# Timing of the K weight tile's preparation in the hand-placed schedule of the first phase

A Trainium2 kernel in Tile, reviewed for correctness before it was run.

## The reference

~~~python
import math
import jax, jax.numpy as jnp
from jax import lax
import numpy as np
D_MODEL = 1024
BATCH = 1
SEQ = 4096
DEPTH = 1
D_MIX = D_MODEL
D_ATTN = D_MIX // 2
D_POOL = D_MIX - D_ATTN
HEAD_DIM = 64
N_Q_HEADS = D_ATTN // HEAD_DIM
N_KV_HEADS = 2
Q_PER_KV = N_Q_HEADS // N_KV_HEADS
D_KV = N_KV_HEADS * HEAD_DIM
WINDOW = 128
BLOCK = 128
N_BUCKETS = 32
MAX_DISTANCE = 128
POOL_WINDOWS = (2, 4, 8, 16)
N_POOL_GROUPS = len(POOL_WINDOWS)
POOL_GROUP = D_POOL // N_POOL_GROUPS
D_IN = 2 * D_ATTN + 2 * D_KV + 2 * D_POOL
EPS = 1e-6
NEG = -1e30
kernel_name = "hymba_bidir_swa_pool_hybrid"
def rmsnorm(x, g):
    xf = x.astype(jnp.float32)
    y = xf * lax.rsqrt(jnp.mean(xf * xf, axis=-1, keepdims=True) + EPS)
    return (y * g.astype(jnp.float32)).astype(x.dtype)
def t5_bucket(rel):
    nb = N_BUCKETS // 2
    max_exact = nb // 2
    ret = jnp.where(rel > 0, nb, 0)
    n = jnp.abs(rel)
    nf = jnp.maximum(n, 1).astype(jnp.float32)
    large = max_exact + (jnp.log(nf / max_exact) / math.log(MAX_DISTANCE / max_exact)
                         * (nb - max_exact)).astype(jnp.int32)
    large = jnp.minimum(large, nb - 1)
    return ret + jnp.where(n < max_exact, n, large)
def banded_attention(q, k, v, rel_bias, sink):
    B, S = q.shape[0], q.shape[1]
    nb = S // BLOCK
    qb = q.reshape(B, nb, BLOCK, N_KV_HEADS, Q_PER_KV, HEAD_DIM)
    pad = ((0, 0), (BLOCK, BLOCK), (0, 0), (0, 0))
    kp = jnp.pad(k, pad).reshape(B, nb + 2, BLOCK, N_KV_HEADS, HEAD_DIM)
    vp = jnp.pad(v, pad).reshape(B, nb + 2, BLOCK, N_KV_HEADS, HEAD_DIM)
    kw = jnp.concatenate([kp[:, :-2], kp[:, 1:-1], kp[:, 2:]], axis=2)
    vw = jnp.concatenate([vp[:, :-2], vp[:, 1:-1], vp[:, 2:]], axis=2)
    scale = HEAD_DIM ** -0.5
    s = jnp.einsum('bnqkgd,bnskd->bnkgqs', qb, kw).astype(jnp.float32) * scale
    qi = jnp.arange(BLOCK)[:, None]
    kj = jnp.arange(3 * BLOCK)[None, :]
    rel = (kj - BLOCK) - qi
    bias = rel_bias.astype(jnp.float32)[t5_bucket(rel)]
    bias = jnp.transpose(bias, (2, 0, 1)).reshape(N_KV_HEADS, Q_PER_KV, BLOCK, 3 * BLOCK)
    key_pos = jnp.arange(nb)[:, None] * BLOCK - BLOCK + jnp.arange(3 * BLOCK)[None, :]
    valid = (jnp.abs(rel) <= WINDOW)[None] & ((key_pos >= 0) & (key_pos < S))[:, None, :]
    s = jnp.where(valid[None, :, None, None], s + bias[None, None], NEG)
    sk = sink.astype(jnp.float32).reshape(1, 1, N_KV_HEADS, Q_PER_KV, 1, 1)
    m = jnp.maximum(jnp.max(s, axis=-1, keepdims=True), sk)
    p = jnp.exp(s - m)
    p = p / (jnp.sum(p, axis=-1, keepdims=True) + jnp.exp(sk - m))
    o = jnp.einsum('bnkgqs,bnskd->bnqkgd', p.astype(v.dtype), vw)
    return o.reshape(B, S, N_Q_HEADS * HEAD_DIM)
def multiscale_pool(u, pool_w, pool_scale):
    B, S, _ = u.shape
    uf = u.astype(jnp.float32)
    c = jnp.concatenate([jnp.zeros((B, 1, D_POOL), jnp.float32), jnp.cumsum(uf, axis=1)], axis=1)
    t = jnp.arange(S)
    outs = []
    for gi, w in enumerate(POOL_WINDOWS):
        left = w // 2
        right = w - 1 - left
        lo = jnp.maximum(t - left, 0)
        hi = jnp.minimum(t + right + 1, S)
        sl = slice(gi * POOL_GROUP, (gi + 1) * POOL_GROUP)
        cg = c[..., sl]
        mean = (cg[:, hi] - cg[:, lo]) / (hi - lo).astype(jnp.float32)[None, :, None]
        outs.append(mean - uf[..., sl])
    y = jnp.stack(outs, axis=2)
    y = jnp.einsum('bsgc,gcd->bsgd', y, pool_w.astype(jnp.float32)).reshape(B, S, D_POOL)
    return (y * pool_scale.astype(jnp.float32)).astype(u.dtype)
def setup_inputs(seed: int = 0) -> dict:
    key = jax.random.key(seed)
    ks = jax.random.split(key, 10)
    f32 = jnp.float32
    x = jax.random.normal(ks[0], (BATCH, SEQ, D_MODEL), f32)
    pre_norm_g = 1.0 + 0.05 * jax.random.normal(ks[1], (DEPTH, D_MODEL), f32)
    w_in = jax.random.normal(ks[2], (DEPTH, D_MODEL, D_IN), f32) * D_MODEL ** -0.5
    rel_bias = 0.5 * jax.random.normal(ks[3], (N_BUCKETS, N_Q_HEADS), f32)
    attn_sink = 0.5 * jax.random.normal(ks[4], (DEPTH, N_Q_HEADS), f32)
    pool_w = jax.random.normal(ks[5], (DEPTH, N_POOL_GROUPS, POOL_GROUP, POOL_GROUP), f32) * POOL_GROUP ** -0.5
    pool_scale = 1.0 + 0.1 * jax.random.normal(ks[6], (DEPTH, D_POOL), f32)
    w_out = jax.random.normal(ks[7], (DEPTH, D_MIX, D_MODEL), f32) * D_MIX ** -0.5
    post_norm_g = 1.0 + 0.05 * jax.random.normal(ks[8], (DEPTH, D_MODEL), f32)
    return {"x": x, "pre_norm_g": pre_norm_g, "w_in": w_in, "rel_bias": rel_bias,
            "attn_sink": attn_sink, "pool_w": pool_w, "pool_scale": pool_scale,
            "w_out": w_out, "post_norm_g": post_norm_g}
def reference(x, pre_norm_g, w_in, rel_bias, attn_sink, pool_w, pool_scale, w_out, post_norm_g):
    B, S, _ = x.shape
    splits = [D_ATTN, D_ATTN + D_KV, D_ATTN + 2 * D_KV,
              2 * D_ATTN + 2 * D_KV, 2 * D_ATTN + 2 * D_KV + D_POOL]
    for l in range(DEPTH):
        h = rmsnorm(x, pre_norm_g[l])
        proj = jnp.einsum('bsd,de->bse', h, w_in[l])
        q, k, v, g_a, u_p, g_p = jnp.split(proj, splits, axis=-1)
        q = q.reshape(B, S, N_Q_HEADS, HEAD_DIM)
        k = k.reshape(B, S, N_KV_HEADS, HEAD_DIM)
        v = v.reshape(B, S, N_KV_HEADS, HEAD_DIM)
        a = banded_attention(q, k, v, rel_bias, attn_sink[l]) * jax.nn.silu(g_a)
        p = multiscale_pool(u_p, pool_w[l], pool_scale[l]) * jax.nn.silu(g_p)
        mixed = jnp.einsum('bse,ed->bsd', jnp.concatenate([a, p], axis=-1), w_out[l])
        x = x + rmsnorm(mixed, post_norm_g[l])
    return x
_drawn_inputs = setup_inputs
def setup_inputs(seed=0):
    import zlib
    import numpy as np
    out = dict(_drawn_inputs(seed))
    spreads = {}
    factors = {'attn_sink': 8.0}
    for name, (base, spread) in spreads.items():
        noise = np.random.default_rng([zlib.crc32(name.encode()), seed]).standard_normal(out[name].shape)
        drawn = base * np.exp(spread * noise) if base else spread * noise
        out[name] = __import__('jax').numpy.asarray(drawn.astype(out[name].dtype))
    for name, factor in factors.items():
        out[name] = (out[name] * factor).astype(out[name].dtype)
    return out
~~~

## The kernel before

This version passed the check below.

Parts that the change does not touch are left out, as marked.

~~~python
from contextlib import ExitStack
import numpy as np
import concourse.bass as bass
import concourse.tile as tile
from concourse import mybir
from concourse._compat import with_exitstack
F32 = mybir.dt.float32
F16 = mybir.dt.float16
BF16 = mybir.dt.bfloat16
I32 = mybir.dt.int32
AF = mybir.ActivationFunctionType
ALU = mybir.AluOpType
PSUM = bass.MemoryType.PSUM
DRAM = bass.MemoryType.DRAM
P = 128
S = 4096
D = 1024
KT = D // P
T = 512
NM = S // T
NB = S // P
BPM = T // P
NH = 8
PT_BUFS = 3
PN_BUFS = 2
QR = 32
NK = 2 * P + QR
W_BUFS = 6
EPS = 1e-6
NEG = -1e30
NF = 4 * P
FR = 32
A_GP, A_GA, A_U = 0, 4, 8
B_K, B_V, B_Q = 0, 1, 2
SB = 12
O11, O12, O21, O22, OT1, OT2, OT4, OT3 = range(8)
HK = KT // 2
UT = 2 * P
NU = S // UT
H_SCALE = 2.0**9
HALF = 2 * P
X_SQ = 1.0 / (D**0.5 * H_SCALE)
W_SCALE = 2.0**14
QKV_EVAC = 2.0**-13
UP_EVAC = 2.0**-35
GA_SCALE = 2.0**-35
P_SCALE = 2.0**14
@with_exitstack
def hybrid_layer(ctx: ExitStack, tc, io, out):
    nc = tc.nc
    ctx.enter_context(nc.allow_low_precision("float16 pairs that carry a float32"))
    const = ctx.enter_context(tc.tile_pool(name="const", bufs=1))
    comm = ctx.enter_context(tc.tile_pool(name="comm", bufs=2))
    dram = ctx.enter_context(tc.tile_pool(name="dram", bufs=1, space=DRAM))
    gemm = ctx.enter_context(tc.tile_pool(name="gemm", bufs=1, space=PSUM))
    banks = [0]
    def bank(name):
        banks[0] += 1
        return gemm.tile([P, T], F32, name=name, tag=f"acc{banks[0] % 3}")
    g_pre = const.tile([P, KT], F32, name="g_pre")
    nc.sync.dma_start(g_pre, io["g_pre"])
    mhalf = const.tile([P, 1], F32, name="mhalf")
    nc.vector.memset(mhalf, -0.5)
    raw = const.tile([P, W_BUFS, D], F32, name="raw")
    ybig = const.tile([P, 4, D], F32, name="ybig")
    xt = const.tile([P, 3, 2, 2, HK, HALF], F16, name="xt")
# ... lines 67 to 74 left out
    sc = const.tile([P, 18], F32, name="sc")
    isc = const.tile([P, 18], F32, name="isc")
    cg = const.tile([P, 8], F32, name="cg")
    usc = const.tile([P, 4], F32, name="usc")
    cga = const.tile([P, 2], F32, name="cga")
    invc = const.tile([P, NH], F32, name="invc")
    negc = const.tile([P, NH], F32, name="negc")
    nsink = const.tile([P, NH], F32, name="nsink")
    rowsc = const.tile([P, KT], F32, name="rowsc")
    sigma = const.tile([P, 1], F32, name="sigma")
    epss = const.tile([P, 1], F32, name="epss")
    psc = const.tile([P, 4], F32, name="psc")
    f_row = dram.tile([NH, 512], F32, name="f_row")
    f_scr = dram.tile([NH, FR + 1, NF], F32, name="f_scr")
    x_scr = dram.tile([NU, P, 2, 2, HK, HALF], F16, name="x_scr")
    rs_scr = dram.tile([NM, T], F32, name="rs_scr")
    yp_scr = dram.tile([NB, P, 4, P], F32, name="yp_scr")
    ga_scr = dram.tile([NB, P, 4, P], F32, name="ga_scr")
    w_scr = dram.tile([8, P, 2, HK, 512], F16, name="w_scr")
    wb_scr = dram.tile([2, P, 2, D], F16, name="wb_scr")
    wq_scr = dram.tile([8, P, 2, 2, 512], F16, name="wq_scr")
    y_scr = dram.tile([NM, 2, P, 2, 2, HK, HALF], F16, name="y_scr")
    def scale_pow(dst, n2, floor, top, op=ALU.add):
        m2 = comm.tile([P, 1], F32, name="m2", tag="m2")
        nc.vector.tensor_reduce(out=m2, in_=n2, axis=mybir.AxisListType.X, op=op)
        m3 = comm.tile([P, 1], F32, name="m3", tag="m3")
# ... lines 101 to 103 left out
        m4 = comm.tile([P, 1], F32, name="m4", tag="m4")
# ... lines 105 to 117 left out
    with ExitStack() as actx:
        pa = actx.enter_context(tc.tile_pool(name="pa", bufs=2))
        pa1 = actx.enter_context(tc.tile_pool(name="pa1", bufs=1))
        psa = actx.enter_context(tc.tile_pool(name="psa", bufs=2, space=PSUM))
        ones16 = pa1.tile([P, P], BF16, name="ones16")
        nc.vector.memset(ones16, 1.0)
        ones32 = pa1.tile([P, P], F32, name="ones32")
        nc.vector.memset(ones32, 1.0)
        wa = pa1.tile([P, 3, 2, 7 * HK, HALF], F16, name="wa")
        cbig = pa1.tile([P, 8, T], F32, name="cbig")
        edge = pa1.tile([P, 4, 16], F32, name="edge")
        pw = pa1.tile([P, 4, P], F32, name="pw")
        wsq = pa1.tile([P, 18], F32, name="wsq")
        osq = pa1.tile([P, KT], F32, name="osq")
# ... lines 132 to 134 left out
        E = mybir.EngineType
# ... lines 136 to 140 left out
        def first_use():
            nc.scalar.activation(pa1.tile([P, 1], F32, name="dummya"), mhalf, AF.Silu)
        def x_load(b):
            nc.sync.dma_start(ybig[:, b], io["x"][b * P : (b + 1) * P, :])
        def x_square(b, eng=None, src=None):
            junk = pa.tile([P, D], BF16, name=f"jk{b}", tag="sq")
            m, i = divmod(b, BPM)
            if i == 0:
                rs_t[m] = pa.tile([P, 2, BPM], F32, name=f"ssq{m}", tag="ssq")
# ... lines 150 to 188 left out
        XB, WB, YB = (2, 1, 0), (0, 2, 1), (1, 0, 2)
# ... lines 190 to 195 left out
        PLACE = {
# ... lines 197 to 199 left out
        def x_nat(b):
            xn_t[b] = pa.tile([P, D], F32, name=f"xn{b}", tag="xn")
# ... lines 202 to 206 left out
        def rs_spread(m):
            rb_t[m] = pa1.tile([P, T], F32, name=f"rb{m}", tag="rb")
# ... lines 209 to 249 left out
        gg = pa.tile([P, KT, P], BF16, name="gg", tag="yt")
# ... lines 251 to 291 left out
        def u_prod(j, half):
            wt = raw_of(("u", j))
            pp = psa.tile([P, 4, P], F32, name=f"wup{j}_{half}", tag="wup", bufs=3)
# ... lines 295 to 308 left out
        def w_square_raw(si):
            t = pa.tile([P, 2, T], F32, name=f"sq{si}", tag="gp", bufs=3)
# ... lines 311 to 314 left out
        def w_norm_raw(si, of):
            first = of not in n2_t
            if first:
                n2_t[of] = psa.tile([P, 2, P], F32, name=f"n2_{of}", tag="n2")
# ... lines 319 to 324 left out
        def w_square(si):
            junk = pa.tile([P, D], BF16, name=f"wj{si}", tag="sq")
            nc.scalar.activation(junk, raw_of(si), AF.Square, accum_out=wsq[:, si : si + 1])
        def norm_prod(name, rhs):
            n2_t[name] = psa.tile([P, KT], F32, name=f"n2_{name}", tag="n2")[:, : rhs.shape[1]]
# ... lines 330 to 468 left out
        def row_load():
            row_t["b"] = pa1.tile([32, NH], F32, name="rbias")
            nc.sync.dma_start(row_t["b"], io["rel_bias"])
            row_t["o"] = pa.tile([32, 512], F32, name="onehot", tag="yt")
            nc.sync.dma_start(row_t["o"], io["onehot"])
        def row_prod():
            row_t["p"] = psa.tile([NH, 512], F32, name="fp", tag="wup", bufs=3)
            nc.tensor.matmul(row_t["p"], row_t["b"], row_t["o"], start=True, stop=True)
        def row_keep():
            row_t["s"] = pa.tile([NH, 512], F32, name="fs", tag="yt")
# ... lines 479 to 486 left out
        def small_loads():
            row_t["sk"] = pa1.tile([P, NH], F32, name="sk")
# ... lines 489 to 492 left out
            row_t["m"] = pa1.tile([P, 3 * P], F32, name="mask")
# ... lines 494 to 508 left out
        def bias_scales():
# ... lines 510 to 512 left out
            for h in range(NH):
                q = SB + B_Q + h % 4
                nc.vector.tensor_tensor(
                    out=invc[:, h : h + 1], in0=sc[:, q : q + 1],
                    in1=sc[:, SB + B_K : SB + B_K + 1], op=ALU.mult,
                )
                nc.vector.tensor_tensor(
                    out=negc[:, h : h + 1], in0=isc[:, q : q + 1],
                    in1=isc[:, SB + B_K : SB + B_K + 1], op=ALU.mult,
                )
            nc.vector.tensor_scalar(
# ... lines 524 to 534 left out
        def out_scales():
            nc.vector.tensor_tensor(
                out=rowsc[:, 0:4], in0=cga[:, 1:2].to_broadcast([P, 4]),
                in1=isc[:, SB + B_V : SB + B_V + 1].to_broadcast([P, 4]), op=ALU.mult,
            )
            nc.vector.tensor_tensor(
# ... lines 541 to 552 left out
        def out_square(k):
            junk = pa.tile([P, D], BF16, name=f"oj{k}", tag="sq")
# ... lines 555 to 618 left out
        def u_tile(m, n):
            if (m, n) not in u_t:
                u_t[m, n] = pa.tile([P, 2, T + 16], F32, name=f"u{m}_{n}", tag="u", bufs=3)
            return u_t[m, n]
        def g_tile(m, n):
            if (m, n) not in g_t:
                g_t[m, n] = pa.tile([P, 2, T], F32, name=f"gp{m}_{n}", tag="gp", bufs=3)
            return g_t[m, n]
        def ga_tile(*key):
            if key not in s_t:
                s_t[key] = pa.tile(
# ... lines 630 to 660 left out
        def pool_tile(m, j):
# ... lines 662 to 665 left out
            for lv in range(j + 1):
                n -= 1 << lv
                nxt = pa.tile([P, T + 16], F32, name=f"ws{m}_{j}_{lv}", tag="ws")
# ... lines 669 to 683 left out
            if m == NM - 1 and j > 1:
                t = pa.tile([P, D], F32, name=f"yt{m}_{j}", tag="xn")[:, :T]
            else:
                t = pa.tile([P, T], F32, name=f"yt{m}_{j}", tag="yt")
# ... lines 688 to 713 left out
        def warm_up():
            junk = psa.tile([P, 512], F32, name="warm", tag="wup", bufs=3)
# ... lines 716 to 762 left out
        QU, QP, QG = 2, 0, 1
        STEPS = (
# ... lines 765 to 768 left out
        def product(m, op, q):
            name, slot, what = STEPS[op]
            if what == "p1":
                acc_t[m, q, "a"] = gemm.tile([P, 2, HALF], F32, name=f"ch{m}_{q}", tag=f"acc{q}")
            elif what == "c11":
                acc_t[m, q, "b"] = psa.tile(
                    [P, 2, HALF], F32, name=f"pb{m}_{q}", tag="wup", bufs=3
                )
            elif what == "c22":
                acc_t[m, q, "a"] = gemm.tile([P, 2, HALF], F32, name=f"cl{m}_{q}", tag=f"acc{q}")
# ... lines 779 to 825 left out
        def plain_ga(m, n, h):
            ga_bank[n, h] = acc = (
                psa.tile([P, 2, HALF], F32, name=f"pg{n}{h}", tag="wup", bufs=3) if n
                else gemm.tile([P, 2, HALF], F32, name=f"pg{n}{h}", tag=f"acc{QG}")
# ... lines 830 to 882 left out
        SLOT = 5.2
        PT = 2.62
        OP = 3 * PT
        MACRO = 7 * OP
# ... lines 887 to 915 left out
        due(4.0, row_load)
        due(11.7, row_prod)
        due(11.8, warm_up)
        due(21.0, row_keep)
        due(30.0, row_store)
        for t, si, i in (
            (16.3, 0, 0), (17.7, 0, 1), (19.0, 2, 0), (20.4, 2, 1), (21.7, 0, 2), (23.0, 2, 2),
            (24.4, 0, 3), (25.7, 2, 3),
        ):
            due(t, mm_block, si, i)
        after0(0, 25.7)
        after0(2, 27.0)
        c_free[:] = []
        def c_free_all():
            c_free[:] = range(4)
        due(21.5, c_free_all)
        def pair_split(s1, t):
            due(t, pair_norm, s1)
            due(t + 0.4, pair_scale, s1)
            due(t + 1.1, pair_scaled, s1)
            for i, si in enumerate((s1, s1 + 2)):
                due(t + 1.4 + 1.2 * i, w_high, si)
                due(t + 2.6 + 1.3 * i, w_low, si)
            if s1 < A_U:
                due(t + 5.3, pair_gate, s1)
        def t_first(s1, t):
            due(t, t_sums, s1)
            for i in (0, 1):
                due(t + 2.8 + 0.7 * i, t_high, s1, i)
                due(t + 3.5 + 0.7 * i, t_low, s1, i)
        def t_last(s1, t):
            for i in (3, 2):
                due(t + 0.7 * (3 - i), t_high, s1, i)
                due(t + 0.7 + 0.7 * (3 - i), t_low, s1, i)
        def both(j, t, d=1.9):
            for i in range(2):
                for half in range(2):
                    due(t + d * i, u_prod, j + 2 * i, half)
                    due(t + 1.1 + 0.9 * half + d * i, u_fold, j + 2 * i, half)
        def tile0(si, t):
            due(t, mm, si)
            after0(si, t + SLOT)
            return t + SLOT
        due(20.9, w_fold, 1)
        due(22.2, w_square, 1)
        due(22.2, w_fold, 3)
        due(23.5, w_square, 3)
        pair_split(1, 25.0)
        for half in range(2):
            due(27.1, u_prod, 0, half)
            due(30.5 + 0.7 * half, u_fold, 0, half)
        t = tile0(1, 29.3)
        t_first(0, 31.9)
        due(32.0, w_square, 8)
        for half in range(2):
            due(t, u_prod, 2, half)
            due(t + 1.9 + 0.7 * half, u_fold, 2, half)
        due(34.7, u_load, 1)
        due(36.4, u_load, 3)
        due(38.0, w_square, 10)
        t = tile0(3, t + 1.9)
        t_last(0, 38.0)
        due(37.9, w_fold, 4)
        due(t + 1.3, w_square, 4)
        due(t + 4.4, w_fold, 6)
        due(t + 5.7, w_square, 6)
        pair_split(8, t)
        both(1, t + 0.4)
        due(t + 4.2, w_square, 9)
        due(t + 6.1, w_square, 11)
        t = tile0(8, t + 4.2)
        t_first(1, t - 1.5)
        due(28.0, w_load_c, 4, 2)
        due(29.0, w_load_c, 6, 3)
        pair_split(9, t - 0.1)
        t = tile0(10, t)
        t_last(1, t + 1.5)
        t = tile0(9, t)
        t_first(8, t - 1.5)
        due(t + 2.5, w_fold, 5)
        due(t + 3.8, w_square, 5)
        due(t - 1.0, w_load, 5, io["w_a"][5])
        due(t + 3.0, w_load, 7, io["w_a"][7])
        pair_split(4, t - 0.1)
        t = tile0(11, t)
        t_last(8, t + 4.0)
        due(t + 0.5, w_fold, 7)
        due(t + 1.8, w_square, 7)
        t = tile0(4, t)
        pair_split(5, t - 0.1)
        t = tile0(6, t)
        t_first(9, t + 5.5)
        t_last(9, t + 10.0)
        t = tile0(5, t)
        t1 = t = tile0(7, t)
        due(t1 - 45.0, edge_load)
        due(t1 - 10.0, x_store, 0, 0)
        due(t1 - 9.0, x_store, 0, 1)
        def x_loads(m, *ts):
            for i, (a, b) in enumerate(ts):
                due(a, x_nat, m * BPM + i)
                due(b, x_nat_square, m * BPM + i)
            due(ts[-1][1] + 1.3, x_scale, m, 0, BPM)
            due(ts[-1][1] + 3.3, rs_row, m)
        x_loads(1, (27.0, 33.0), (28.0, 35.0), (36.0, 42.0), (37.0, 44.0))
        due(t1 - 16.0, rs_spread, 1)
        for i in range(4):
            due(t1 - 26.0 + 0.2 * i, y_load, 1, i)
            due(t1 - 10.5 + 1.3 * i, y_scale, 1, i)
        cast(1, "A11", t1 - 6.0)
        cast(1, "A12", t1 - 4.7)
        due(t1 + 1.0, x_store, 1, 0)
        cast(1, "A22", t1 + 0.2)
        cast(1, "A21", t1 + 1.4)
        due(t1 + 6.0, x_store, 1, 1)
        for i, name in enumerate(("S1", "S3", "S2", "S4")):
            due(t1 + 4.0 + 1.25 * i, x_sum, name)
        cast(1, "S2", t1 + 9.0)
        cast(1, "S1", t1 + 10.2)
        x_loads(2, (t1 - 20, t1 - 8), (t1 - 18, t1 + 4), (t1 - 6, t1 + 6), (t1 + 6, t1 + 13))
        due(t1 + 27.0, rs_spread, 2)
        for i, n, h in ((0, 0, 0), (1, 1, 0), (2, 0, 1), (3, 1, 1)):
            due(t1 + 5.24 * i, plain_ga, 1, n, h)
            due(t1 + 5.24 * i + 5.4, plain_gates, 1, n, h)
            due(t1 + 5.24 * i + 6.9, ga_store, 1, n, h)
        t_first(4, t1 + 14.3)
        t_last(4, t1 + 18.5)
        t_first(5, t1 + 19.5)
        t_last(5, t1 + 24.0)
        def macro_x(m, t, op, s21, s4, s3, ys):
            cast(m, "S4", s4)
            cast(m, "S3", s3)
            if m > 1:
                cast(m, "S2", t + 8.7)
                cast(m, "S1", t + 9.7)
            if m + 1 == NM:
                return
            due(s21, y_load, m + 1, 0)
            due(s21 + 0.1, y_load, m + 1, 3)
            due(s3 + 1.6, y_load, m + 1, 1)
            due(s3 + 1.7, y_load, m + 1, 2)
            for y, d in zip((0, 3, 1, 2), ys):
                due(d, y_scale, m + 1, y)
            cast(m + 1, "A11", op(4) + 0.8)
            cast(m + 1, "A12", op(4) + 3.9)
            due(op(4) + 7.0, x_store, m + 1, 0)
            late = 0.1 if m == 1 else 1.9
            cast(m + 1, "A22", op(6) + late)
            cast(m + 1, "A21", op(6) + late + 1.1)
            due(op(6) + 6.0, x_store, m + 1, 1)
            for i, name in enumerate(("S1", "S3", "S2", "S4")):
                due(T0[m + 1] - (0.8 if m == 1 else 2.86) + 1.25 * i, x_sum, name)
        def x_ahead(m, t, spread=50.0):
            if m < NM:
                x_loads(m, (t + 3, t + 11.8), (t + 4, t + 12.9), (t + 14, t + 41.0), (t + 15, t + 42.1))
                due(t + spread, rs_spread, m)
        T0 = [0.0, t1] + [t1 + 21.0 + 14 * PT + MACRO * i for i in range(NM - 1)]
        def at_(m, t, fn, *args):
            due(T0[m] + t, fn, *args)
        def wb_tile(j, m, g, q, n, h):
            si = SB + j
            at_(m, g - 12.0, w_load, si, io["w_b"][j])
            at_(m, g, w_fold_act, si, 0)
            at_(m, g + 2.6, w_fold_act, si, 1)
            at_(m, q, w_square, si)
            at_(m, n, w_norm, si)
            at_(m, n + 0.5, w_scale, si)
            at_(m, n + 1.2, w_scaled, si)
            at_(m, h, wb_high, j)
            at_(m, h + 1.2, wb_low, j)
            at_(m, h + 3.2, wb_store, j)
        def wo_rows(k, m, first=6.0):
            at_(m, -10.0, wo_load, k)
            at_(m, -9.9, wo_load, HK + k)
            at_(m, 3.4, wo_scale, k)
            at_(m, 4.5, wo_scale, HK + k)
            at_(m, first - 0.3, wo_sum1, k)
            for o, h in ((O11, first), (O21, 15.1), (OT1, 24.4), (OT4, 27.0)):
                at_(m, h, wo_high, k, o)
                at_(m, h + 1.2, wo_low, k, o)
                at_(m, h + 3.2, wo_store, k, o)
            at_(m, 25.7, wo_sum2, k)
        def load_x_first(u):
            nc.sync.dma_start(xt[:, 1 + u], x_scr[u])
        def q_pair(c, m, d, sums, *parts):
            s1, s2 = Q1 + c, Q1 + c + 2
            at_(m, d - 9.0, w_load, s1, io["w_b"][B_Q + c])
            at_(m, d - 8.9, w_load, s2, io["w_b"][B_Q + c + 2])
            for t, si, part in ((3.4, s1, 0), (6.0, s1, 1), (8.6, s2, 0), (11.2, s2, 1)):
                at_(m, d + t, w_fold_act, si, part)
            at_(m, d + 15.0, w_square, s1)
            at_(m, d + 17.0, w_square, s2)
            at_(m, d + 22.0, pair_norm, s1)
            at_(m, d + 22.5, pair_scale, s1)
            at_(m, d + 23.2, pair_scaled, s1)
            at_(*sums, q_sums, c)
            for g, (mm, h) in enumerate(parts):
                at_(mm, h, q_high, c, g)
                at_(mm, h + 1.2, q_low, c, g)
                at_(mm, h + 3.2, q_store, c, g)
        for j, m in ((B_V, 1), (B_K, 5)):
            wb_tile(j, m, 27.0, 37.9, 39.5, 43.3)
        q_pair(0, 2, 0.0, (3, 2.0), (2, 24.4), (2, 27.0), (3, 5.4), (3, 6.6))
        q_pair(1, 3, 5.0, (4, 1.5), (3, 29.4), (3, 32.0), (4, 4.2), (4, 5.4))
        at_(1, 30.0, small_loads)
        at_(1, 41.0, gate_scale)
        at_(1, 41.4, out_scales)
        for k, (m, a, b) in enumerate((
            (1, 46.0, 59.0), (1, 58.0, 71.0), (1, 70.0, 77.5), (2, 20.5, 33.3), (2, 34.0, 46.4),
            (3, 1.2, 12.2), (3, 19.0, 30.0), (3, 21.0, 34.5),
        )):
            at_(m, a, out_load, k)
            at_(m, b, out_square, k)
        at_(3, 39.5, out_norm)
        at_(3, 40.1, out_sigma)
        at_(3, 1.0, bias_rows)
        at_(6, 1.0, bias_scales)
        for k in range(HK):
            wo_rows(k, 4 + k, 9.6 if k == 0 else 6.0)
        at_(7, 31.5, wb_load)
        at_(7, 20.5, bias_load)
        at_(7, 20.6, gain_load)
        at_(7, 34.0, load_x_first, 0)
        at_(7, 49.0, load_x_first, 1)
        for m in range(1, NM):
            at_(m, 13.0, y_store, m, 0)
            at_(m, 38.0 if m == 1 else 30.0, y_store, m, 1)
        for h in range(NH):
            at_(7, 28.0 + 1.2 * h, bias_head, h)
        for m in range(1, NM):
            t0 = T0[m]
            if m == 1:
                quads, z = (QU, QP), t0 + 21.0
            else:
                quads, z = (QU, QP, QG), t0
            step = len(quads) * PT
            def op_at(i, z=z, step=step):
                return z + i * step
            if m == 1:
                macro_x(
                    1, t0, op_at, t0 + 15.0, op_at(2) + 0.3, op_at(2) + 1.5,
                    (t0 + 34.0, t0 + 35.2, t0 + 41.0, t0 + 43.6),
                )
                x_ahead(3, t0 + 10.0)
            else:
                macro_x(
                    m, t0, op_at, t0 + 11.5, t0 + 17.2, t0 + 19.1,
                    (t0 + 21.0, t0 + 22.2, t0 + 28.5, t0 + 29.7),
                )
                x_ahead(m + 2, t0)
            for i in range(7):
                for c, q in enumerate(quads):
                    t = op_at(i) + c * PT
                    due(t, product, m, i, q)
                    after(m, i, q, t + PT + 0.1)
        with tc.manual_schedule(engines={E.PE, E.DVE, E.Activation, E.Pool, E.SP}):
            for t, n, fn, args in sorted(plan, key=lambda s: s[:2]):
                fn(*args)
    pb = ctx.enter_context(tc.tile_pool(name="pb", bufs=2, reuse_waits="tile"))
    pb1 = ctx.enter_context(tc.tile_pool(name="pb1", bufs=1, reuse_waits="tile"))
    ps_s = ctx.enter_context(tc.tile_pool(name="ps_s", bufs=1, space=PSUM, reuse_waits="tile"))
    ps_o = ctx.enter_context(tc.tile_pool(name="ps_o", bufs=1, space=PSUM, reuse_waits="tile"))
    wo = {
        o: pb1.tile([P, 2, HK, 512], F16, name=f"wo{o}")
        for o in (O11, O21, O22, OT1, OT2, OT4, OT3)
    }
    wo[O12] = wo[OT4]
    RK = 4 * UT
    k_all = pb1.tile([P, 2, RK], F16, name="k_all")
    wq_b = pb1.tile([P, 3, 2, 2, HK, P], F16, name="wq_b")
    p_all = pb1.tile([P, 4, 3 * P], F32, name="p_all")
    q_t, v_t = {}, {}
    def rb(b):
        return NB - 1 - b
    def ru(u):
        return NU - 1 - u
    def x_slot(m, name):
        if m == 0:
            return xt[:, 1 + "XW".index(name)]
        return xt[:, (m - 1 + {"X": 0, "Y": 1, "Z": 2, "W": 0}[name]) % 3]
    def x_half(u):
        m, h = divmod(ru(u), 2)
        return x_slot(m, "XW"[h])
    def x_spare(u):
        return xt[:, 2 - u].rearrange("p s a k t -> p (s a) k t")
    def load_x(m, name):
        if m < NM:
            src = x_scr[2 * m + "XW".index(name)] if name in "XW" else y_scr[m, "YZ".index(name)]
            nc.sync.dma_start(x_slot(m, name), src)
    def wq(slot):
        return wq_a[:, slot] if slot < 4 else wq_b[:, slot - 4]
    def load_wq(i, slot):
        nc.sync.dma_start(
            wq(slot).rearrange("p a j k c -> p (a j k c)"),
            wq_scr[i].rearrange("p a j d -> p (a j d)"),
        )
    def split_h(dst_h, acc):
        nc.scalar.mul(dst_h, acc, QKV_EVAC)
    def split_l(dst_h, dst_l, acc):
        nc.vector.scalar_tensor_tensor(
            out=dst_l, in0=acc, scalar=QKV_EVAC, in1=dst_h, op0=ALU.mult, op1=ALU.subtract
        )
    def project_t(acc, j, x):
        n = 0
        for k in range(KT):
            for w, a in ((0, 0), (1, 0), (0, 1)):
                nc.tensor.matmul(
                    acc, wkv[:, w, j, k, :], x[:, k // HK, a, k % HK, :], start=(n == 0),
                    stop=(n == 3 * KT - 1),
                )
                n += 1
    pt, p_t, s_t, nm_t, den_t, rd_t, pn_t = {}, {}, {}, {}, {}, {}, {}
    def keys(b):
        return [kb for kb in range(3) if 0 <= rb(b) - 1 + kb < NB]
    plan = []
    def due(t, fn, *args):
        plan.append((t, len(plan), fn, args))
    s_bank = [ps_s.tile([P, 2, 512], F32, name=f"s{i}") for i in range(2)]
    def scores(b, half):
        u, tl = b // 2, rb(b) % 2 * P
        kbs = keys(b)
        first = (rb(b) - 1 + kbs[0]) * P
        if 0 < b < NB - 2:
            parts = [(QR * r, QR, QR * r, QR * r + NK) for r in range(P // QR)]
        else:
            parts = [(0, P, 0, len(kbs) * P)]
        s_t[b, half] = s_bank
        for jj in range(2):
            for n, (qi, ki) in enumerate(((0, 0), (1, 0), (0, 1))):
                for r0, nr, lo, hi in parts:
                    k0 = (first + lo) % RK
                    cut = min(hi, lo + RK - k0)
                    for c0, c1, kc in ((lo, cut, k0), (cut, hi, 0)):
                        for gg in range(2 * (c1 > c0)):
                            a = slice(64 * gg, 64 * gg + 64)
                            nc.tensor.matmul(
                                s_bank[jj][r0 : r0 + nr, gg, c0:c1],
                                q_t[u, half][a, qi, jj, tl + r0 : tl + r0 + nr],
                                k_all[a, ki, kc : kc + c1 - c0], start=(n == 0 and c0 == lo),
                                stop=(n == 2 and c1 == hi), skip_group_check=True,
                            )
    def logits(b, half, i):
        kbs = keys(b)
        nk, lo, j0 = len(kbs) * P, kbs[0] * P, 2 * half
        if i == 0:
            nm_t[b, half] = pb.tile([P, 4], F32, name=f"nm{b}_{half}", tag="nm")
            den_t[b, half] = pb.tile([P, 4], F32, name=f"den{b}_{half}", tag="den")
            rd_t[b, half] = pb.tile([P, 2, 4], F32, name=f"rd{b}_{half}", tag="rd")
            p_t[b, half] = p_all
        jj, gg = divmod(i, 2)
        hh, h = 2 * gg + jj, 4 * gg + j0 + jj
        nc.vector.tensor_tensor_reduce(
            out=p_t[b, half][:, hh, :nk], in0=s_t[b, half][jj][:, gg, :nk],
            in1=bias[:, h, lo : lo + nk], scale=negc[:, h : h + 1], scalar=nsink[:, h : h + 1],
            op0=ALU.add, op1=ALU.min, accum_out=nm_t[b, half][:, hh : hh + 1],
        )
    def exps(b, half, i):
        nk = len(keys(b)) * P
        jj, gg = divmod(i, 2)
        hh = 2 * gg + jj
        p = p_t[b, half]
        nc.scalar.activation(
            p[:, hh, :nk], p[:, hh, :nk], AF.Exp, bias=nm_t[b, half][:, hh : hh + 1],
            scale=-1.0, accum_out=den_t[b, half][:, hh : hh + 1],
        )
    def sinks(b, half):
        nc.vector.tensor_tensor(
            out=rd_t[b, half][:, 1].rearrange("p (g j) -> p g j", g=2),
            in0=nm_t[b, half].rearrange("p (g j) -> p g j", g=2),
            in1=nsink.rearrange("p (g j) -> p g j", g=2)[:, :, 2 * half : 2 * half + 2],
            op=ALU.subtract,
        )
    def sink_exps(b, half):
        es = rd_t[b, half][:, 1]
        nc.scalar.activation(es, es, AF.Exp)
    def denominators(b, half):
        den, rd = den_t.pop((b, half)), rd_t[b, half]
        nc.vector.tensor_tensor(out=den, in0=den, in1=rd[:, 1], op=ALU.add)
        nc.vector.reciprocal(rd[:, 0], den)
        nc.vector.tensor_scalar(
            out=rd[:, 0], in0=rd[:, 0], scalar1=P_SCALE, scalar2=None, op0=ALU.mult
        )
    def prob_view(b, half):
        nk = len(keys(b)) * P
        return pn_t[b, half][:, : 8 * nk].rearrange("p (v h k) -> p v h k", v=2, h=4)
    def probs(b, half, i):
        nk = len(keys(b)) * P
        if i == 0:
            pn_t[b, half] = pb.tile(
                [P, 2 * 4 * 3 * P], F16, name=f"pn{b}_{half}", tag="pn", bufs=PN_BUFS
            )
        nc.scalar.activation(
            prob_view(b, half)[:, 0, i], p_t[b, half][:, i, :nk], AF.Copy,
            scale=rd_t[b, half][:, 0, i : i + 1],
        )
    def rests(b, half, i):
        nk = len(keys(b)) * P
        pn4 = prob_view(b, half)
        nc.vector.scalar_tensor_tensor(
            out=pn4[:, 1, i], in0=p_t[b, half][:, i, :nk], scalar=rd_t[b, half][:, 0, i : i + 1],
            in1=pn4[:, 0, i], op0=ALU.mult, op1=ALU.subtract,
        )
    def turn(b, half):
        kbs = keys(b)
        t = pb.tile([P, 2 * 4 * 3, P], F16, name=f"pt{b}_{half}", tag="pt", bufs=PT_BUFS)
# ... lines 1321 to 1387 left out
    def proj_k(u, i):
        kv_t[u] = gemm.tile([P, 2, UT], F32, name=f"kv{u}", tag=f"acc{i}")
        project_t(kv_t[u][:, 0], B_K, x_half(u))
    def proj_v(u):
        x = x_half(u)
        av = kv_t[u][:, 1].rearrange("p (b d) -> p b d", b=2)
        for i in range(2):
            n = 0
            for k in range(KT):
                for a, w in ((0, 0), (0, 1), (1, 0)):
                    nc.tensor.matmul(
                        av[:, i], x[:, k // HK, a, k % HK, i * P : (i + 1) * P],
                        wkv[:, w, B_V, k, :],
                        start=(n == 0), stop=(n == 3 * KT - 1),
                    )
# ... lines 1403 to 1412 left out
    def keep_v(u):
        v_t[u] = pb.tile([P, 2, 2, P], F16, name=f"vv{u}", tag="v", bufs=3)
# ... lines 1415 to 1418 left out
    def q_acc(key, bank):
        kv_t[key] = gemm.tile([P, 2, UT], F32, name="aq" + "_".join(map(str, key)), tag=f"acc{bank}")
# ... lines 1421 to 1436 left out
    def q_tile(u, half):
        q_t[u, half] = pb.tile([P, 2, 2, UT], F16, name=f"q{u}_{half}", tag=f"q{half}", bufs=1)
# ... lines 1439 to 1449 left out
    Q_STEPS = {
# ... lines 1451 to 1458 left out
    def q_keep(m):
        kq[m, 1] = pb.tile([P, 2, UT], F32, name=f"kq1_{m}", tag="kq1", bufs=1)
        nc.scalar.mul(kq[m, 1], kv_t[m, "p1"], QKV_EVAC)
    def q_join(m, what, i, o):
        if o == 2 and what == "p5":
            kq[m, 2] = pb.tile([P, 2, UT], F32, name=f"kq2_{m}", tag="kq2", bufs=1)
# ... lines 1465 to 1474 left out
    def load_ga(b):
        ga_t[b] = pb.tile([P, 4, P], F32, name=f"gb{b}", tag="gb", bufs=1)
        nc.sync.dma_start(ga_t[b], ga_scr[rb(b)])
    def values(b):
        kbs = keys(b)
        o_ps = o_t[b] = ps_o.tile([P, 4, P], F32, name=f"o{b}", tag="o")
# ... lines 1481 to 1494 left out
    def gate(b):
        at[b] = pb.tile([P, 4, P], F32, name=f"at{b}", tag="at")
# ... lines 1497 to 1505 left out
    def high(u, name, f):
        if u:
            tag = {"12": "s1"}.get(name, name)
            y = pb.tile([P, 4, 2, P], F16, name=f"y{name}_{u}", tag=f"y{tag}", bufs=1)
# ... lines 1510 to 1530 left out
    def pool_in(u, i):
        yf[u, i] = pb.tile([P, 4, P], F32, name=f"yf{i}_{u}", tag=f"yf{i}", bufs=1)
        nc.sync.dma_start(yf[u, i], yp_scr[rb(2 * u + i)])
    def sum1(u):
        yf[u, 2] = pb.tile([P, 4, P], F32, name=f"s1_{u}", tag="s1", bufs=1)
# ... lines 1536 to 1551 left out
    LO, HI = slice(0, 512), slice(512, D)
    last_z = {}
    def last_product(i, name, o, c, first):
        if first:
            n = {(1, 0): 0, (1, 1): 2, (0, 0): 1}.get((i, c))
            last_z[i, c] = (
                gemm.tile([P, 512], F32, name=f"z{i}{c}", tag=f"acc{n}") if n is not None
# ... lines 1559 to 1575 left out
    def last_square(i, c):
        junk = pb.tile([P, 512], BF16, name=f"jkz{i}{c}", tag="junk", bufs=1)
# ... lines 1578 to 1581 left out
    def product(u, name, o, tag, acc=None):
        y = y_t.pop((u, name))
        if acc is None:
            z_t[u, tag] = gemm.tile([P, 512], F32, name=f"m{name}_{u}", tag=f"acc{tag}")
# ... lines 1586 to 1594 left out
    def open_unit(u):
        if u > 1:
            mo_t[u] = [pb.tile([P, D], F32, name=f"mo{u}_0", tag="mo0", bufs=2)]
# ... lines 1598 to 1601 left out
        ss_t[u] = pb.tile([P, 4], F32, name=f"ss{u}", tag="ss")
# ... lines 1603 to 1605 left out
    def open_second(u):
        mo_t[u].append(pb.tile([P, D], F32, name=f"mo{u}_1", tag="mo1", bufs=1))
    def square(u, i, c, bank=None):
        junk = pb.tile([P, 512], BF16, name=f"jkb{u}_{i}{c}", tag="junk", bufs=1)
# ... lines 1610 to 1628 left out
    def mean(u, i):
        ss = ss_t[u]
        ms = pb.tile([P, 1], F32, name=f"ms{u}_{i}", tag="ms")
# ... lines 1632 to 1635 left out
        rs_t[u, i] = pb.tile([P, 1], F32, name=f"rs{u}_{i}", tag="rs")
# ... lines 1637 to 1657 left out
    dummy = pb1.tile([P, 1], F32, name="dummy")
# ... lines 1659 to 1686 left out
    M = 2.6
# ... lines 1688 to 1840 left out
    V, G = nc.vector, nc.gpsimd
# ... lines 1842 to 1956 left out
    E = mybir.EngineType
# ... lines 1958 to 1978 left out
def kernel(x, pre_norm_g, w_in, rel_bias, attn_sink, pool_w, pool_scale, w_out, post_norm_g):
# ... lines 1980 to 2008 left out
    io = {
        n: nc.dram_tensor(f"in_{n}", a.shape, mybir.dt.from_np(a.dtype), kind="ExternalInput").ap()
        for n, a in arrays.items()
    }
    out = nc.dram_tensor("out_0", (S, D), F32, kind="ExternalOutput").ap()
# ... lines 2014 to 2018 left out
~~~

## The change

The first phase lists its work as timed entries, sorts them and issues them by hand, filling the gaps between the large matrix products with weight preparation. The K and V weight tiles are each loaded, folded with the pre-norm gain, squared, normalised, scaled, split into float16 pairs and stored to `wb_scr` by `wb_tile`. The change places the K tile's preparation one macro step later, in macro 6 instead of macro 5. The V tile stays in macro 1, and the reload of both tiles stays in macro 7.

~~~diff
--- before.py
+++ after.py
@@ -1112,9 +1112,9 @@
             for g, (mm, h) in enumerate(parts):
                 at_(mm, h, q_high, c, g)
                 at_(mm, h + 1.2, q_low, c, g)
                 at_(mm, h + 3.2, q_store, c, g)
-        for j, m in ((B_V, 1), (B_K, 5)):
+        for j, m in ((B_V, 1), (B_K, 6)):
             wb_tile(j, m, 27.0, 37.9, 39.5, 43.3)
         q_pair(0, 2, 0.0, (3, 2.0), (2, 24.4), (2, 27.0), (3, 5.4), (3, 6.6))
         q_pair(1, 3, 5.0, (4, 1.5), (3, 29.4), (3, 32.0), (4, 4.2), (4, 5.4))
         at_(1, 30.0, small_loads)
~~~

## The check

The check is the build for the chip, then a run in the instruction-level simulator with its race detector on. The run must end, and the outputs must be finite and agree with the reference within bounds. The ways it can end:

A. it passes
B. a data race: two accesses to the same memory (SBUF, PSUM or DRAM) that nothing orders, a PSUM bank conflict among them
C. a semaphore race: a wait that different increments can meet, or an increment or clear that is not ordered with a wait and can change what the wait sees
D. deadlock or hang: instructions wait on each other for ever, whether the build finds the cycle, the simulator stops, or the run times out
E. NaN or inf turns up in an output or on the way
F. wrong values: finite, but they differ from the reference by more than the check allows
G. a read of memory that was never written or still holds another tile's data, or an access out of bounds
H. the build refuses the kernel: no space, an operand or instruction that the hardware rules do not allow, or a check of the builder such as low-precision accumulation
I. the chip stops the program with an error

## The review, before the run

**How order is decided.** `at_(m, t, ...)` adds `T0[m] + t` to `plan`. The loop `for t, n, fn, args in sorted(plan, ...)` then calls the functions in that order under `tc.manual_schedule`. Plan time is therefore program order. Tile derives its dependencies from that order, so a read issued before its producer gets only a write-after-read edge and never waits for the value.

**Step length.** `OP = 3 * PT = 7.86` and `MACRO = 7 * OP = 55.02`. For m >= 2, consecutive `T0` differ by 55.02.

**The scale of K: the least trusted place.** `wb_tile(B_K, m, 27.0, 37.9, 39.5, 43.3)` issues these entries:
- `w_load` at +15.0
- folds at +27.0 and +29.6
- `w_square` at +37.9
- `w_norm` at +39.5
- `w_scale` at +40.0
- `w_scaled` at +40.7
- the high and low splits at +43.3 and +44.5
- `wb_store` at +46.5

From their names and the `scale_pow` helper, `w_scale` and `w_scaled` produce `sc` and `isc` in column `SB + B_K` = 12.

The consumer is `bias_scales`, still at `at_(6, 1.0, bias_scales)`. It reads `in1=sc[:, SB + B_K : SB + B_K + 1]` and `in1=isc[:, SB + B_K : SB + B_K + 1]` for every head.

- Before: the scale is at T0[5]+40.0 and the reader at T0[6]+1.0 = T0[5]+56.02, so the reader comes about 16 units later.
- After: the reader is at T0[6]+1.0 and the scale at T0[6]+40.0, so the reader comes 39 units earlier.

No other visible entry computes column 12. `q_pair` covers the Q columns and the other `wb_tile` covers V. `sc` and `isc` are `const` tiles with bufs=1, so no earlier tile held those bytes. No visible memset fills them, although a few setup lines are not shown. The column is never-written SBUF, which the simulator holds as NaN.

**Consequence.** Each of the products for `invc` and `negc` multiplies a valid Q scale by NaN. `bias_scales` is not repeated after `w_scale`. `negc` is the `scale` operand of `logits` for every block and head, so the NaN would reach the exponentials and the output. A NaN check on the way would stop earlier, at the first product for `invc` in `bias_scales`.

**Race.** The late write to column 12 follows the read in program order on a tracked tile, so Tile orders it. This is a wrong order, not an unordered pair.

**Checked and safe.**
- `wb_store` of K at T0[6]+46.5 precedes `wb_load` at T0[7]+31.5 = T0[6]+86.52, so `wb_scr` is complete when reloaded.
- Raw slots: `wo_rows(2, 6)` uses at least two from T0[6]-10 to about +28.2 and K uses at least one from +15 to about +46.5. The next two loads come at T0[7]-10 = T0[6]+45.02. Demand stays within `W_BUFS = 6`, and macro 5 had the same pattern.
- `n2` PSUM: one more normalisation in macro 6 repeats macro 5's pattern, and `out_norm` is back in macro 3.
- `out_scales` and `gate_scale` run in macro 1. The shown part of `out_scales` uses V's column, which has not moved.
- Q scales come from `pair_scale` in macros 2 and 3, well before `bias_scales`.
- Shapes, dtypes, tile counts and pool sizes are unchanged, and no new cyclic wait appears.

**E against G.** The cause is a never-written read. Since the simulator represents it by a NaN fill, the likely first report is the NaN. An explicit uninitialised-read report would be G. Finite wrong values would need a hidden initialisation of `sc` and `isc`.

Chances: A 3, B 2, C 1, D 2, E 53, F 4, G 33, H 2, I 0.

Forecast: E

## The result

The version read memory that it had not written, or went out of bounds.

~~~text
RuntimeError: Attempt to read data for sbuf tensor sc_73 (id: 11) accessed memory that's uninitialized
~~~

## The repair

A later version passed the same check. Against the failing version:

~~~diff
--- before.py
+++ after.py
@@ -1099,41 +1099,41 @@
             nc.sync.dma_start(xt[:, 1 + u], x_scr[u])
         def q_pair(c, m, d, sums, *parts):
             s1, s2 = Q1 + c, Q1 + c + 2
             at_(m, d - 9.0, w_load, s1, io["w_b"][B_Q + c])
             at_(m, d - 8.9, w_load, s2, io["w_b"][B_Q + c + 2])
             for t, si, part in ((3.4, s1, 0), (6.0, s1, 1), (8.6, s2, 0), (11.2, s2, 1)):
                 at_(m, d + t, w_fold_act, si, part)
             at_(m, d + 15.0, w_square, s1)
             at_(m, d + 17.0, w_square, s2)
-            at_(m, d + 22.0, pair_norm, s1)
-            at_(m, d + 22.5, pair_scale, s1)
-            at_(m, d + 23.2, pair_scaled, s1)
+            at_(m, d + 21.0, pair_norm, s1)
+            at_(m, d + 21.5, pair_scale, s1)
+            at_(m, d + 22.2, pair_scaled, s1)
             at_(*sums, q_sums, c)
             for g, (mm, h) in enumerate(parts):
                 at_(mm, h, q_high, c, g)
                 at_(mm, h + 1.2, q_low, c, g)
                 at_(mm, h + 3.2, q_store, c, g)
-        for j, m in ((B_V, 1), (B_K, 6)):
+        for j, m in ((B_V, 1), (B_K, 5)):
             wb_tile(j, m, 27.0, 37.9, 39.5, 43.3)
         q_pair(0, 2, 0.0, (3, 2.0), (2, 24.4), (2, 27.0), (3, 5.4), (3, 6.6))
         q_pair(1, 3, 5.0, (4, 1.5), (3, 29.4), (3, 32.0), (4, 4.2), (4, 5.4))
         at_(1, 30.0, small_loads)
         at_(1, 41.0, gate_scale)
         at_(1, 41.4, out_scales)
         for k, (m, a, b) in enumerate((
             (1, 46.0, 59.0), (1, 58.0, 71.0), (1, 70.0, 77.5), (2, 20.5, 33.3), (2, 34.0, 46.4),
             (3, 1.2, 12.2), (3, 19.0, 30.0), (3, 21.0, 34.5),
         )):
             at_(m, a, out_load, k)
             at_(m, b, out_square, k)
         at_(3, 39.5, out_norm)
-        at_(3, 40.1, out_sigma)
+        at_(4, 1.2, out_sigma)
         at_(3, 1.0, bias_rows)
         at_(6, 1.0, bias_scales)
         for k in range(HK):
             wo_rows(k, 4 + k, 9.6 if k == 0 else 6.0)
         at_(7, 31.5, wb_load)
         at_(7, 20.5, bias_load)
         at_(7, 20.6, gain_load)
         at_(7, 34.0, load_x_first, 0)
         at_(7, 49.0, load_x_first, 1)
~~~

## Which parts matter

Each of these was run through the same check:

- only the part of the repair at lines 1108 to 1110 (from `at_(m, d + 22.0, pair_norm, s1)`) of the failing version: read memory that it had not written, or went out of bounds, as before
- only the part of the repair at lines 1116 to 1116 (from `for j, m in ((B_V, 1), (B_K, 6)):`) of the failing version: passed the check
- only the part of the repair at lines 1130 to 1130 (from `at_(3, 40.1, out_sigma)`) of the failing version: read memory that it had not written, or went out of bounds, as before

## Why

**The lines.** The change turns `for j, m in ((B_V, 1), (B_K, 5)):` into `for j, m in ((B_V, 1), (B_K, 6)):`. The next line, `wb_tile(j, m, 27.0, 37.9, 39.5, 43.3)`, then places all of K's preparation in macro 6. The consumer of K's scale stays where it was: `at_(6, 1.0, bias_scales)`.

**The arithmetic.** `at_` adds `T0[m]` to each time, and `for t, n, fn, args in sorted(plan, key=lambda s: s[:2]):` calls the functions in order of time. From m = 2 on, consecutive `T0` differ by `MACRO = 7 * OP`, which is 7 × 3 × 2.62 = 55.02.

Inside `wb_tile`, `w_scale` falls at n + 0.5 = 40.0 and `w_scaled` at n + 1.2 = 40.7.

- Before the change: the scale is called at T0[5]+40.0 and T0[5]+40.7. `bias_scales` is called at T0[6]+1.0 = T0[5]+56.02, after both.
- After the change: `bias_scales` is called at T0[6]+1.0, while the scale comes at T0[6]+40.0 and T0[6]+40.7, 39 units too late.

**The message.** `bias_scales` reads `in1=sc[:, SB + B_K : SB + B_K + 1]`, which is column 12 + 0 = 12 of `sc`, in its loop over the heads. Among the lines shown, the product into `invc` is the first statement there to touch that column. The `isc` product follows it. Column 12 has no other writer among the entries shown, and `sc` is a `const` tile with `bufs=1`, so nothing earlier filled those bytes. The tool reports `Attempt to read data for sbuf tensor sc_73 (id: 11) accessed memory that's uninitialized`, which names that tensor and that kind of read.

Dependency tracking cannot help. The read comes first in program order, so the later write is only ordered behind it.

**The repair.** Setting the pair back to `(B_K, 5)` puts `w_scale` and `w_scaled` ahead of `bias_scales` again. Run alone, this line passed the check. It is a cure: the reader now follows its producer in program order, and the value it takes is the K scale.

The other two parts are not needed to cure this fault, and neither cures it alone. Moving `pair_norm`, `pair_scale` and `pair_scaled` one unit earlier in `q_pair`, run alone, failed as before. Moving `out_sigma` from `at_(3, 40.1, ...)` to `at_(4, 1.2, ...)`, run alone, also failed as before.

**What is not settled.** The message gives neither a column nor an instruction. The bodies of `w_scale` and `w_scaled` and the first lines of `bias_scales` are not printed, so column 12 and the `invc` product as the exact failing read are inferred from the names, the index arithmetic and the runs of the parts. Keeping K in macro 6 and moving `bias_scales` past T0[6]+40.7 would restore the same order (not run). Whether it would still come before every use of `invc`, `negc` and the other results of `bias_scales` is not shown in full.

## On a chip

Yes, by the code: the instructions would run in the same order, so `invc` and `negc` would be formed from whatever bytes lay in the K columns of `sc` and `isc`, and `negc` is the `scale` of every `logits` call, so wrong outputs with no error are the likely result. Nothing shown says what unwritten SBUF holds on the chip, and this was not run there.

## The review in hindsight

The review found the cause: the line, the column and the 39 units between reader and writer. It chose E instead of G. The step that went wrong is "Since the simulator represents it by a NaN fill, the likely first report is the NaN."

That took it as likelier, without support, that the unwritten bytes would be noticed as a value, in a product or later, than at the read; the review did name an explicit uninitialised-read report and gave G 33. The review's own trace places the read of `sc[:, SB + B_K : SB + B_K + 1]` before any product exists. A check on the read itself therefore has to fire before any check on results. The fault was also a never-written read by its nature, with the NaN only a consequence, and that favoured G.

Its remaining checks, on raw slots, `wb_scr` and the Q scales, were contradicted by no run shown.

## What to carry to other kernels

When a producer moves in a hand-timed plan, list every consumer of each value it writes, the small scale columns as well as the large stored tiles, and compare absolute times across steps. Here the DRAM reload still came after its store, while the reader of a one-column scale had been overtaken. Automatic dependency tracking follows the order in which the instructions are issued, here the sorted plan, so it does not turn a read placed before its only write into a wait. When the cause is a never-written read, this simulator can report it at the read itself, as here, before any NaN is seen downstream; nothing shown says that a chip reports it at all.
